# A change to a kernel

A Trainium2 kernel in raw Bass. Each change is traced through the code before it is run; then its result is given, and at the end why.

## The inputs

From the reference program:

~~~python
D_MODEL = 1024
BATCH = 1
SEQ = 256
DEPTH = 1
HEAD_DIM = 64
FOX_HEADS = 8
NSA_HEADS = 8
NSA_KV_HEADS = 2
CMP_BLOCK = 32
CMP_STRIDE = 16
CMP_HIDDEN = 256
SLC_BLOCK = 64
SLC_TOPK = 16
WINDOW = 512
Q_BLOCK = 128
N_GROUPS = 4
EXPERTS_PER_GROUP = 4
N_EXPERTS = N_GROUPS * EXPERTS_PER_GROUP
TOP_K_IN_GROUP = 2
D_EXPERT = 512
RMS_EPS = 1e-6
NEG_INF = -1e30
FORCE_SCORE = 1e4
FOX_W = FOX_HEADS * HEAD_DIM
NSA_W = NSA_HEADS * HEAD_DIM
NSA_KV_W = NSA_KV_HEADS * HEAD_DIM
IN_COLS = (FOX_W, FOX_W, FOX_W, FOX_HEADS,
           NSA_W, NSA_KV_W, NSA_KV_W, NSA_KV_W, NSA_KV_W, NSA_KV_W, NSA_KV_W, 3 * NSA_HEADS,
           D_MODEL, D_MODEL)
D_IN = sum(IN_COLS)
DEPTH_2 = 2
EXPAND = 2
MIX_WIDTH = EXPAND * D_MODEL
HG_WIDTH = MIX_WIDTH // 2
HG_HEAD_DIM = 128
HG_HEADS = HG_WIDTH // HG_HEAD_DIM
HG_CHUNK = 64
ATT_WIDTH = MIX_WIDTH - HG_WIDTH
ATT_HEAD_DIM = 64
ATT_HEADS = ATT_WIDTH // ATT_HEAD_DIM
ATT_KV_HEADS = max(1, ATT_HEADS // 8)
WINDOW_2 = 128
def setup_inputs(seed=0):
    out = dict(first_inputs(seed))
    for name, value in second_inputs(seed + 1).items():
        if name != "x":
            out[name + "_2"] = value
    return out
def setup_inputs(seed=0):
    import zlib
    import numpy as np
    out = dict(_drawn_inputs(seed))
    spreads = {}
    factors = {'norm_mix_g': 3.344,
     'fox_q_g': 8.0,
     'fox_k_g': 8.0,
     'nsa_q_g': 8.0,
     'nsa_k_g': 8.0,
     'cmp_k_pos': 3.819,
     'b_group': 22.898,
     'b_router': 30.946,
     'lb_param_2': 50.584,
     'sinks_2': 21.055,
     'cmp_v_pos': 5.132,
     'norm_ffn_g': 3.996,
     'g_pre_2': 4.814,
     'g_post_2': 7.105,
     'g_head_2': 7.11}
    for name, (base, spread) in spreads.items():
        noise = np.random.default_rng([zlib.crc32(name.encode()), seed]).standard_normal(out[name].shape)
        drawn = base * np.exp(spread * noise) if base else spread * noise
        out[name] = jnp.asarray(drawn.astype(out[name].dtype))
    for name, factor in factors.items():
        out[name] = (out[name] * factor).astype(out[name].dtype)
    return out
~~~

## The kernel

This version passes the check below. Parts that the changes do not touch are left out, as marked.

~~~python
from contextlib import ExitStack
import numpy as np
import concourse.bass as bass
from concourse import mybir
from concourse.alu_op_type import AluOpType as ALU
ACT = mybir.ActivationFunctionType
F32 = mybir.dt.float32
F32R = mybir.dt.float32r
U32 = mybir.dt.uint32
I32 = mybir.dt.int32
AX = mybir.AxisListType.X
P = 128
S = 256
TT = S // P
D = 1024
KT = D // P
# ... lines 17 to 34 left out
AHEAD = 9
# ... lines 36 to 62 left out
T_Z, T_GATE, T_UP, T_OUT, T_MOE, T_L2 = 0, 24, 40, 48, 56, 248
# ... lines 64 to 166 left out
        self.engine, self.seen = engine, {}
    def wait_ge(self, sem, n):
        if n > self.seen.get(sem.name, 0):
            self.engine.wait_ge(sem, n)
            self.seen[sem.name] = n
# ... lines 172 to 183 left out
def build(nc, panels, x_in, prm_in, lay_in, pre_in, post_in, head_in, c1_in, c2_in, out):
    ctx = ExitStack()
    with ctx:
        V, A, T, G = nc.vector, nc.scalar, nc.tensor, nc.gpsimd
# ... lines 188 to 200 left out
        g_in, ident, x_tok = head[:, 0:KT], head[:, KT:KT + P], head[:, KT + P:KT + P + TT * D]
# ... lines 202 to 224 left out
        scr = sb("scr", 2048)
        stat = sb("stat", 1024)
# ... lines 227 to 239 left out
        ps = ctx.enter_context(nc.psum_tensor("ps", [P, 8, 512], F32))
        def bank(b, n=1):
            return ps[:, b, :] if n == 1 else ps[:, b:b + n, :].rearrange("p a b -> p (a b)")
        def prmc(name, a=0, b=None):
            lo, hi = PRM[name]
            return prm[:, lo + a:(hi if b is None else lo + b)]
        def c1(name):
            return cst[:, C1[name][0]:C1[name][1]]
# ... lines 248 to 275 left out
        ld_x, ld_x1, ld_prm, ld_c1, ld_lay, ld_c2, ld_pre, ld_post, st_out = (
            sem("ld_" + n) for n in ("x", "x1", "prm", "c1", "lay", "c2", "pre", "post", "out"))
# ... lines 278 to 283 left out
        dve_step, act_step, pool_step = sem("dve_step"), sem("act_step"), sem("pool_step")
        norm_sq, norm_ms, norm_rs, norm_x, norm_T, norm_hi, norm_lo = (
            sem("norm_" + n) for n in ("sq", "ms", "rs", "x", "T", "hi", "lo"))
        ffn_mm, ffn_sq, ffn_ms, ffn_rs, ffn_x, ffn_T, ffn_hi, ffn_lo = (
            sem("ffn_" + n) for n in ("mm", "sq", "ms", "rs", "x", "T", "hi", "lo"))
        x_new = sem("x_new")
# ... lines 290 to 302 left out
        logit_mm, logit_T, route_mm, soft_in, soft_e, own, rank_mm, flagged, chosen, weights, sel_T, sel_out, row_mm, rows = (
            sem(n) for n in ("logit_mm", "logit_T", "route_mm", "soft_in", "soft_e", "own", "rank_mm", "flagged", "chosen", "weights",
                             "sel_T", "sel_out", "row_mm", "rows"))
        rs_hi, rs_lo, comb_mm, comb = sem("rs_hi"), sem("rs_lo"), sem("comb_mm"), sem("comb")
# ... lines 307 to 321 left out
        dv, ac, po = Steps(dve_step), Steps(act_step), Steps(pool_step)
# ... lines 323 to 349 left out
        def tt(o, a, b, op):
            return V.tensor_tensor(o, a, b, op)
# ... lines 352 to 392 left out
        lg = small3(20)
        e16 = lg[:, :, 4:20].rearrange("p a (g j) -> p a g j", g=4)
        ge, gr, goh, gm, gi = small3(4), small(2), small3(4), small(2), small(2)
# ... lines 396 to 398 left out
        lg_T = buf_c[0:64, 0:TT * S]
# ... lines 400 to 409 left out
        pick_hi, pick_lo = zin_r[:, 0:TT * D], zin_r[:, TT * D:2 * TT * D]
# ... lines 411 to 426 left out
        def sp_program():
# ... lines 428 to 443 left out
            for a in range(TT):
                sp.wait_ge(x_new, 14 + 2 * a)
                nc.sync.dma_start(out[0, a * P:(a + 1) * P, :], x3[:, a, :]).then_inc(st_out, 16)
            sp.wait_ge(st_out, 32)
        def pe_program():
# ... lines 449 to 452 left out
            def turn128(o, a, n=P):
                return T.transpose(o, a, ident[0:n, 0:n])
# ... lines 455 to 613 left out
            def values(job):
# ... lines 615 to 622 left out
                for kt in range(2):
                    for e in range(2):
                        half, cc = slice(e * HD, (e + 1) * HD), c + e * HD
# ... lines 626 to 629 left out
            def compress(step):
                if step < 2:
# ... lines 632 to 636 left out
                    for a in range(TT):
                        m = turn128(ps[:, 7, a * P:(a + 1) * P], z3[:, a, zc:zc + P])
# ... lines 639 to 652 left out
                elif step == 5:
                    pe.wait_ge(cmp_a, 1)
                    for i in range(2):
                        m = turn128(ps[:, 7, i * P:(i + 1) * P], scr[:, i * P:(i + 1) * P])
                elif step == 6:
                    pe.wait_ge(cmp_v, 3)
                    pe.wait_ge(ld_prm, 16)
                    for c in range(2):
                        w2 = prmc(("w2_k", "w2_v")[c])
                        for i in range(2):
                            m = T.matmul(ps[0:64, 7, c * 64:(c + 1) * 64],
                                         scr[:, 512 + (2 * i + c) * 64:512 + (2 * i + c + 1) * 64],
                                         w2[:, i * 64:(i + 1) * 64], start=i == 0, stop=i == 1)
                elif step == 7:
                    pe.wait_ge(cmp_n, 1)
                    m = turn128(ps[0:64, 7, 0:64], scr[0:64, 768:832], 64)
# ... lines 669 to 674 left out
                elif step < 11:
# ... lines 676 to 679 left out
                    for r in range(PAIRS):
                        c = 1024 + (a * 4 + r) * 64
                        m = turn128(ps[0:64, (7, 2)[a], r * P:(r + 1) * P], scr[:, c:c + 64])
                else:
                    a = step - 11
                    pe.wait_ge(cmp_a, 3 + a)
                    m = T.matmul(ps[:, (7, 3)[a], :], vc_bd, scr[0:64, a * 512:(a + 1) * 512], start=True, stop=True)
# ... lines 687 to 701 left out
                m.then_inc(taken, 1)
            def op_rows(k, a):
                return hi3[:, k, a * P:(a + 1) * P], lo3[:, k, a * P:(a + 1) * P]
            def out_take(t, rows_at, k, start, stop):
                w = weights_of(t)
                for h in range(2):
# ... lines 708 to 716 stand in the diff
                            m = mm3(ps[:, 4 + 2 * a + h, :], op_rows(k, a), w[h], False, k == KT - 1)
                        if a == 1:
                            m.then_inc(taken, 1)
                    if a == 0:
                        m.then_inc(ffn_mm, 1)
# ... lines 722 to 758 stand in the diff
                                pe.wait_ge(rows, k - 3)
                            for y in (pick_hi, pick_lo):
                                m = T.matmul(ps[:, 3 + k % 4, :], y[:, a * D + k * P:a * D + (k + 1) * P],
                                             sel_r[:, a * 512:(a + 1) * 512], start=a == 0 and y is pick_hi,
                                             stop=a == 1 and y is pick_lo)
                            if a == 1:
# ... lines 765 to 772 left out
            def select_turns(i):
                pe.wait_ge(sel_out, i)
                for f in range(2):
                    for a in range(TT):
                        c = (a * 4 + 2 * i + f) * P
                        m = turn128(ps[:, 7, f * S + a * P:f * S + (a + 1) * P], sel[:, c:c + P])
                m.then_inc(sel_T, 1)
            def hidden_turn(e):
# ... lines 781 to 785 left out
                for k in range(4):
                    c = e % 2 * 512 + k * P
                    m = turn128(ps[:, 6, k * P:(k + 1) * P], hid[:, c:c + P])
                m.then_inc(hid_T, 1)
            def expert(t):
                g, r = divmod(t - T_MOE, MOE_TAKES)
# ... lines 792 to 819 left out
            def full_pass():
                for a in range(TT):
                    pe.wait_ge(f_x, 8 * a)
                    pe.wait_ge(f_add, 2 * a)
                    for k in range(KT):
                        m = turn128(ps[:, 4 + k // 4, k % 4 * P:(k % 4 + 1) * P], scr[:, a * D + k * P:a * D + (k + 1) * P])
                    m.then_inc(f_T, 1)
                    pe.wait_ge(f_x, 8 * (a + 1))
                    for n, (e, m_) in enumerate(full_order):
                        o, n_e = a * len(full_order) + n, a * N_EXP + e
                        pe.wait_ge(f_ld, 32 * (o + 1))
                        if m_ < 2:
# ... lines 832 to 838 left out
                            if m_ == 1:
                                pe.wait_ge(f_hid, n_e + 1)
                                pe.wait_ge(f_gate, n_e + 1)
                                for k in range(4):
                                    m = turn128(ps[:, 4, k * P:(k + 1) * P], full_h[:, k * P:(k + 1) * P])
# ... lines 844 to 1014 left out
        def dve_program():
            fed = [0]
            def feed(n):
                for p in pieces[fed[0]:n]:
                    if p.hi == "dve":
                        dve.wait_ge(*landed(p.load, p.part))
                        dve.wait_ge(taken, p.free)
                        V.tensor_copy(hi_of(p), raw_of(p)).then_inc(w_hi_done["dve"], 1)
                    if p.lo == "dve":
                        dve.wait_ge(w_hi_done[p.hi], p.hi_count)
                        tt(lo_of(p), raw_of(p), hi_of(p).bitcast(F32), ALU.subtract).then_inc(w_lo_done["dve"], 1)
                fed[0] = max(fed[0], n)
            def settle():
                dve.wait_ge(dv.sem, dv.n)
# ... lines 1029 to 1031 left out
            def norm_scale(a):
                dve.wait_ge(norm_rs, a + 1)
                for c in range(2):
                    o = slice(a * D + c * 512, a * D + (c + 1) * 512)
                    ts(scr[:, o], x_tok[:, o], stat[:, 2 + a:3 + a], None, ALU.mult).then_inc(norm_x, 1)
            def norm_los(a, c):
                dve.wait_ge(ld_x, 16)
                for k in range(4 * c, 4 * c + 4):
                    dve.wait_ge(norm_hi, k // 2 * 2 + 2 if a == 0 else KT + k // 4 * 4 + 4)
                    V.scalar_tensor_tensor(lo3[:, k, a * P:(a + 1) * P], norm_at(a, k),
                                           g_in[:, k:k + 1], hi3[:, k, a * P:(a + 1) * P].bitcast(F32), ALU.mult,
                                           ALU.subtract).then_inc(norm_lo, 1)
# ... lines 1044 to 1087 left out
            def log_in(_):
# ... lines 1089 to 1092 left out
                tt(lf, lx, la, ALU.subtract).then_inc(forget, 1)
                dve.wait_ge(po.sem, 2)
                by_pair = [y.rearrange("p (a r e) -> p a e r", a=TT, e=2) for y in (lx, la)]
                tt(fx.rearrange("p (a e r) -> p a e r", a=TT, e=2)[:, :, :, 0:4], *by_pair, ALU.subtract).then_inc(forget, 1)
            def fox_k_(_):
                for i in range(2):
                    dve.wait_ge(side_T, 3 + i)
                    ts(fox_k[:, i * 512:(i + 1) * 512], ps[:, 4 + i, :], prmc("fk_g"), None, ALU.mult).then_inc(side, 1)
# ... lines 1101 to 1103 left out
            def lower(_):
# ... lines 1105 to 1109 left out
                tt(e_l, lbp, m_both, ALU.subtract).then_inc(bound_x, 1)
# ... lines 1111 to 1115 left out
                tt(gw, gw, bc(prmc("g_ffn"), 20), ALU.mult).then_inc(route_w, 1)
                dve.wait_ge(route_hi, 1)
                tt(wr3[:, :, 32:52], gw, wr3[:, :, 0:20].bitcast(F32), ALU.subtract).then_inc(route_lo, 1)
# ... lines 1119 to 1136 left out
                tt(kf_l, e_l, fl_l, ALU.subtract).then_inc(bounds, 1)
            def nsa_side(n):
                kind = SIDES[n][1]
                dve.wait_ge(side_T, 6 + n)
                if kind == "q":
                    c = n // 2 * 512
                    ts(buf_b[:, c:c + 512], ps[:, side_bank(n), :], prmc("nq_g"), HD ** -0.5, ALU.mult, ALU.mult).then_inc(side, 1)
                else:
                    ts(win_k if kind == "window" else slc_k, ps[:, side_bank(n), 0:S], prmc("nk_g"), None, ALU.mult).then_inc(side, 1)
# ... lines 1146 to 1200 left out
            def values_out(job):
                o = value_of(job)
                dve.wait_ge(value_mm, job + (2 if ends(job) == 0 else 1))
                if job < FOX_JOBS:
                    hi, lo = fox_rows(job)
                    dve.wait_ge(value_hi, job + 1)
                    tt(lo, o, hi.bitcast(F32), ALU.subtract).then_inc(value_out, 1)
# ... lines 1208 to 1226 left out
            def up_split(_):
                for r in range(PAIRS):
                    dve.wait_ge(up_hi, r + 1)
                    o = operand(1024 + r * S, S)
                    tt(tm(o[1]), z3[:, :, ZNQ + r * P:ZNQ + (r + 1) * P], tm(o[0].bitcast(F32)),
                       ALU.subtract).then_inc(up_lo, 1)
            def att_split(arg):
                l, a = arg
                for h in range(2):
                    dve.wait_ge(split_hi, 4 * l + 2 * a + h + 1)
                    c = ZQA + h * 512
                    tt(att_lo[:, a, c:c + 512], zb3[:, a, c:c + 512],
                       att_hi[:, a * D + h * 512:a * D + (h + 1) * 512].bitcast(F32), ALU.subtract).then_inc(split_lo, 1)
            def cmp_weigh(_):
                sc3 = scr[:, 1024:1536].rearrange("p (h n) -> p h n", n=CMP_PAD)
# ... lines 1242 to 1244 left out
                dv(V.tensor_reduce(sm, sc3, AX, ALU.add))
                settle()
                dv(V.reciprocal(sm, sm))
# ... lines 1248 to 1251 left out
                dv(tt(fc3, fc3, bc(c1("any"), 8), ALU.mult))
                settle()
                tt(sc3, sc3, bc(fc, CMP_PAD), ALU.mult).then_inc(cmp_f, 1)
            def compress(step):
# ... lines 1256 to 1261 left out
                elif step == 2:
                    dve.wait_ge(cmp_v, 2)
                    dve.wait_ge(cmp_z, 2)
                    for c in range(2):
                        pos = prmc(("pos_k", "pos_v")[c])
# ... lines 1267 to 1272 left out
                elif step == 5:
                    dve.wait_ge(cmp_mm, 5)
                    V.tensor_copy(scr[:, 512:768], ps[:, 7, 0:256]).then_inc(cmp_v, 1)
                elif step == 6:
                    kcn, sq, ss = scr[0:64, 768:832], scr[0:64, 832:896], stat[0:64, 288:289]
# ... lines 1278 to 1284 left out
                    dv(V.tensor_reduce(ss, sq, AX, ALU.add))
# ... lines 1286 to 1289 left out
                elif step == 7:
                    dve.wait_ge(cmp_mm, 7)
                    for g in range(2):
                        i = ts(kc_bd[g * HD:(g + 1) * HD, g * 32:(g + 1) * 32], ps[0:64, 7, g * 32:(g + 1) * 32],
                               prmc("nk_g")[0:64, :], None, ALU.mult)
                    i.then_inc(cmp_v, 1)
                elif step == 8:
                    sc = scr[:, 1024:1536]
# ... lines 1298 to 1300 left out
                    tt(sc, ps[:, 7, :], c1("cmp"), ALU.add).then_inc(cmp_v, 1)
                    dve.wait_ge(cmp_v, 6)
                    dv(V.tensor_reduce(mx, sc3, AX, ALU.max))
                    settle()
                    tt(sc3, sc3, bc(mx, CMP_PAD), ALU.subtract).then_inc(cmp_s, 1)
# ... lines 1306 to 1311 left out
                    cmp_sums[0] += 1
            def ffn_sum(a):
                if a == 0:
                    dve.wait_ge(ffn_mm, 1)
                else:
                    dve.wait_ge(taken, T_MOE)
# ... lines 1318 to 1326 stand in the diff
                    ts(scr[:, o], x_tok[:, o], stat[:, 2 + a:3 + a], None, ALU.mult).then_inc(ffn_x, 1)
            def ffn_lo_(a):
                for c in range(2):
                    dve.wait_ge(ffn_hi, 2 * a + c + 1)
                    tt(lo3[:, 4 * c:4 * c + 4, a * P:(a + 1) * P], ps[:, 2 + 2 * a + c, :].rearrange("p (k t) -> p k t", k=4),
                       hi3[:, 4 * c:4 * c + 4, a * P:(a + 1) * P].bitcast(F32), ALU.subtract).then_inc(ffn_lo, 1)
# ... lines 1333 to 1343 stand in the diff
                    settle()
                    tt(e_, src, bc(smx, 4), ALU.subtract).then_inc(soft_in, 1)
                    dve.wait_ge(soft_e, n)
                    dv(V.tensor_reduce(r, e_, AX, ALU.add))
                    settle()
                    dv(V.reciprocal(r, r))
                def top1(src, oh, m, i_):
                    dv(V.tensor_reduce(m, src, AX, ALU.max))
                    settle()
                    dv(tt(oh, src, bc(m, 4), ALU.is_equal))
                    settle()
                    dv(tt(oh, oh, first, ALU.mult))
                    settle()
# ... lines 1357 to 1373 stand in the diff
                settle()
                for a in range(TT):
                    if a == 1:
                        dv(V.scalar_tensor_tensor(rank[:, 4:8], ps[:, 1, 8:12], -1.0, rank[:, 4:8], ALU.mult, ALU.add))
                        settle()
# ... lines 1379 to 1385 stand in the diff
                settle()
                dv(ts(over, over, 0.0, None, ALU.max))
                settle()
                dv(V.tensor_reduce(most, over, AX, ALU.max))
                settle()
                V.tensor_copy(flag[:, 0:1], most).then_inc(flagged, 1)
                dv(tt(pg, gm, gr, ALU.mult))
                dv(tt(sel4, e16, bc(goh, 4), ALU.mult))
                settle()
                dv(V.tensor_reduce(ein, sel4.rearrange("p a g j -> p a j g"), AX, ALU.add))
# ... lines 1396 to 1410 left out
                dv(V.reciprocal(msum, msum))
# ... lines 1412 to 1419 left out
                for a in range(TT):
                    tt(comb2.rearrange("p (a g j) -> p a g j", a=TT, g=4)[:, a, :, :], bc(goh[:, a, :], 4),
                       oh1[:, a, :].unsqueeze(1).to_broadcast([P, 4, 4]), ALU.mult).then_inc(weights, 1)
            def hidden_lo(e):
                dve.wait_ge(hid_hi, e + 1)
                o = operand(1024 + e % 2 * 512, 512)
                tt(o[1], ps[:, 6, :], o[0].bitcast(F32), ALU.subtract).then_inc(hid_lo, 1)
            def expert_out(t):
                g, r = divmod(t - T_MOE, MOE_TAKES)
# ... lines 1429 to 1434 left out
                if t == T_MOE + 4:
# ... lines 1436 to 1445 left out
                if kind == "down" and j == 3 and i == 3:
                    for h in range(2):
                        dve.wait_ge(group_hi, 2 * g + h + 1)
                        tt(out_lo[g][:, h * 512:(h + 1) * 512], ps[:, 4 + h, :],
                           out_hi[:, g * D + h * 512:g * D + (h + 1) * 512].bitcast(F32),
                           ALU.subtract).then_inc(group_out, 1)
# ... lines 1452 to 1472 left out
            def combine():
                def row_sum(b):
                    dve.wait_ge(back_mm, b + 1)
                    xs = x_tok[:, b * 512:(b + 1) * 512]
                    tt(xs, xs, ps[:, b, :], ALU.add).then_inc(x_new, 1)
# ... lines 1478 to 1597 left out
            def hg_turn(arg):
                l, j = arg
                for b in (2 * j, 2 * j + 1):
                    dve.wait_ge(back_hi, 4 * l + b + 1)
                    o = operand(b * 512, 512)
                    V.scalar_tensor_tensor(o[1], ps[:, b, :], lay_of(l, 0, 1), o[0].bitcast(F32), ALU.mult,
                                           ALU.subtract).then_inc(back_lo, 1)
            def y_part(l, a, h):
# ... lines 1606 to 1608 left out
                tt(scr[:, b * 512:(b + 1) * 512], ps[:, 4 + b, :], post[:, h * 512:(h + 1) * 512], ALU.mult).then_inc(tail_y, 1)
# ... lines 1610 to 1617 left out
            def y_add(l, a):
                dve.wait_ge(tail_y, 4 * l + 2 * a + 2)
                dve.wait_ge(tail_rs, 2 * l + a + 1)
                for h in range(2):
                    c = slice((2 * a + h) * 512, (2 * a + h + 1) * 512)
                    V.scalar_tensor_tensor(x_tok[:, c], scr[:, c], stat[:, 1012 + a:1013 + a], x_tok[:, c], ALU.mult,
                                           ALU.add).then_inc(x_new, 1)
# ... lines 1625 to 1628 left out
            def pre_scale(l, a):
                dve.wait_ge(ld_pre, 16 * (l + 1))
                dve.wait_ge(pre_rs, 2 * l + a + 1)
                for h in range(2):
                    c = slice((2 * a + h) * 512, (2 * a + h + 1) * 512)
                    V.scalar_tensor_tensor(scr[:, c], x_tok[:, c], stat[:, 4 + a:5 + a], g_row[:, h * 512:(h + 1) * 512],
                                           ALU.mult, ALU.mult).then_inc(pre_x, 1)
            def pre_los(l, a, c):
                dve.wait_ge(pre_hi, 4 * l + 2 * a + c + 1)
                tt(lo3[:, 4 * c:4 * c + 4, a * P:(a + 1) * P], ps[:, 4 + 2 * a + c, :].rearrange("p (k t) -> p k t", k=4),
                   hi3[:, 4 * c:4 * c + 4, a * P:(a + 1) * P].bitcast(F32), ALU.subtract).then_inc(pre_lo, 1)
# ... lines 1640 to 1651 left out
            def ahead(t):
                steps(t)
                feed(fed_at(t))
# ... lines 1655 to 1660 left out
            feed(2)
            norm_los(0, 0)
            feed(4)
            norm_los(0, 1)
            feed(8)
# ... lines 1666 to 1670 left out
            for t in range(T_Z, T_GATE):
# ... lines 1672 to 1678 left out
                if t == T_Z + 13:
                    behind(t)
                    feed(2 * t + AHEAD)
                    continue
                if t != T_Z + 10:
                    feed(2 * t + AHEAD)
# ... lines 1685 to 1688 left out
            for t in range(T_UP, T_OUT):
# ... lines 1690 to 1699 left out
                if which:
                    dve.wait_ge(out_free[b], 13 + i // 2)
                    tt(g[0], g[0], g[1], ALU.add).then_inc(mix, 1)
                    for n in ((i,) if i < 2 else (2, 3) if i == 3 else ()):
                        dve.wait_ge(mix_hi, n + 1)
                        o = operand(n * 512, 512)
                        tt(o[1], gates[:, 2 * n * S:(2 * n + 2) * S], o[0].bitcast(F32), ALU.subtract).then_inc(mix_lo, 1)
                behind(t)
# ... lines 1708 to 1721 stand in the diff
            for t in range(T_MOE, T_L2):
                feed(2 * t + AHEAD)
                expert_out(t)
            dve.wait_ge(flagged, 1)
            more = V.value_load(flag[0:1, 0:1], min_val=0, max_val=S)
            crowded(dve, "dve", more, far, full_pass)
            combine()
            for l in range(LAYERS):
# ... lines 1730 to 1746 left out
                feed(2 * t1 + 2)
                pre_sum(l + 1, 0)
                feed(2 * t1 + 3)
                pre_scale(l + 1, 0)
                feed(2 * t1 + 6)
# ... lines 1752 to 1757 left out
                feed(2 * t1 + 7)
                pre_sum(l + 1, 1)
                feed(2 * t1 + 8)
                pre_scale(l + 1, 1)
                feed(2 * t1 + 9)
                for c in range(2):
                    pre_los(l + 1, 1, c)
        def act_program():
            fed = [0]
            def copy(o, a, scale=1.0):
                return A.activation(o, a, ACT.Copy, scale=scale)
            def feed(n):
                for p in pieces[fed[0]:n]:
                    if p.hi == "act":
                        act.wait_ge(*landed(p.load, p.part))
                        act.wait_ge(taken, p.free)
                        copy(hi_of(p), raw_of(p)).then_inc(w_hi_done["act"], 1)
                fed[0] = max(fed[0], n)
            def norm_square(a):
                act.wait_ge((ld_x, ld_x1)[a], 16)
                A.activation(scr[:, a * D:(a + 1) * D], x3[:, a, :], ACT.Square,
                             accum_out=stat[:, a:a + 1]).then_inc(norm_sq, 1)
            def norm_his(a, c):
                for k in range(4 * c, 4 * c + 4):
                    act.wait_ge(norm_T, k // 2 + 1 if a == 0 else 4 + k // 4 + 1)
                    copy(hi3[:, k, a * P:(a + 1) * P], norm_at(a, k), g_in[:, k:k + 1]).then_inc(norm_hi, 1)
# ... lines 1784 to 1789 left out
            def lower(_):
                e_l = stat[:, 768:784]
                act.wait_ge(route_w, 1)
                copy(wr3[:, :, 0:20], prmc("w_route").rearrange("p (k n) -> p k n", k=KT)).then_inc(route_hi, 1)
# ... lines 1794 to 1810 left out
            def turn_out_(job):
                act.wait_ge(turn_mm, job + 1)
                act.wait_ge(value_mm, job - 1)
                copy(pt_of(job).rearrange("p (e c) -> p e c", e=2), ps[:, 4:6, 0:384]).then_inc(turn_out, 1)
# ... lines 1815 to 1825 left out
            def qf_on(arg):
# ... lines 1827 to 1829 left out
                c = slice(j * 1024, (j + 1) * 1024)
# ... lines 1831 to 1836 left out
            def values_out(job):
                if job < FOX_JOBS:
                    act.wait_ge(value_mm, job + 1)
                    copy(fox_rows(job)[0], value_of(job)).then_inc(value_hi, 1)
            def up_split(_):
                act.wait_ge(cmp_v, 8)
                for r in range(PAIRS):
                    act.wait_ge(value_out, 9 + r)
                    copy(tm(op_hi[:, 1024 + r * S:1024 + (r + 1) * S]),
                         z3[:, :, ZNQ + r * P:ZNQ + (r + 1) * P]).then_inc(up_hi, 1)
            def att_split(arg):
                l, a = arg
                act.wait_ge(value_out, L1_JOBS + SWA_PAIRS * (l + 1))
                for h in range(2):
                    c = ZQA + h * 512
                    copy(att_hi[:, a * D + h * 512:a * D + (h + 1) * 512], zb3[:, a, c:c + 512]).then_inc(split_hi, 1)
            def compress(step):
                if step == 4:
                    act.wait_ge(side, 9)
                    act.wait_ge(cmp_mm, step)
                    A.activation(scr[:, 0:256], ps[:, 7, 0:256], ACT.Gelu_apprx_tanh).then_inc(cmp_a, 1)
                elif step == 8:
                    act.wait_ge(cmp_s, 1)
                    A.activation(scr[:, 1024:1536], scr[:, 1024:1536], ACT.Exp).then_inc(cmp_a, 1)
                elif step in (9, 10):
# ... lines 1862 to 1864 left out
                    copy(scr[0:64, a * 512:(a + 1) * 512], ps[0:64, (7, 2)[a], :]).then_inc(cmp_a, 1)
            def expert_rows(g, h):
                if g == 0:
                    act.wait_ge(rows, 2 * h + 2)
                else:
                    act.wait_ge(taken, T_MOE + MOE_TAKES * (g - 1) + UP_AT[3] + 4)
                c = g * 1024 + h * 256
                copy(op_hi[:, h * 256:(h + 1) * 256], rows_in[:, c:c + 256]).then_inc(xg_hi, 1)
            def ffn_square(a):
                act.wait_ge(x_new, 2 * a + 2)
                A.activation(buf_d[:, a * D:(a + 1) * D], x_tok[:, a * D:(a + 1) * D], ACT.Square,
                             accum_out=stat[:, a:a + 1]).then_inc(ffn_sq, 1)
            def ffn_his(a):
                for c in range(2):
                    act.wait_ge(ffn_T, 2 * a + c + 1)
                    copy(hi3[:, 4 * c:4 * c + 4, a * P:(a + 1) * P],
                         ps[:, 2 + 2 * a + c, :].rearrange("p (k t) -> p k t", k=4)).then_inc(ffn_hi, 1)
            def pick_his(a):
                for c in range(2):
                    o = slice(a * D + c * 512, a * D + (c + 1) * 512)
                    act.wait_ge(ffn_x, 2 * a + c + 1)
                    copy(pick_hi[:, o], scr[:, o]).then_inc(rs_hi, 1)
# ... lines 1887 to 1897 stand in the diff
                        expert_rows(0, k // 2)
            def hidden_hi(e):
                act.wait_ge(hid_T, e + 1)
                c = 1024 + e % 2 * 512
                copy(op_hi[:, c:c + 512], ps[:, 6, :]).then_inc(hid_hi, 1)
            def expert_out(t):
                g, r = divmod(t - T_MOE, MOE_TAKES)
# ... lines 1905 to 1917 left out
                if kind == "down" and j == 3 and i == 3:
                    act.wait_ge(taken, t + 1)
                    for h in range(2):
                        copy(out_hi[:, g * D + h * 512:g * D + (h + 1) * 512], ps[:, 4 + h, :]).then_inc(group_hi, 1)
                if t - T_MOE in SELECT_AT:
                    n = SELECT_AT.index(t - T_MOE)
                    act.wait_ge(sel_T, n + 1)
                    copy(selT_r[:, n * 512:(n + 1) * 512], ps[:, 7, :]).then_inc(sel_out, 1)
# ... lines 1926 to 1929 left out
            def full_pass():
                for a in range(TT):
                    for k in range(KT):
                        act.wait_ge(f_T, a + 1)
                        copy(full_x[:, k * P:(k + 1) * P], ps[:, 4 + k // 4, k % 4 * P:(k % 4 + 1) * P],
                             prmc("g_ffn", k, k + 1)).then_inc(f_x, 1)
                    for n, (e, m) in enumerate(full_order):
# ... lines 1937 to 1945 left out
                        elif m == 1:
                            act.wait_ge(f_turn, n_e + 1)
                            copy(full_hT, ps[:, 4, :]).then_inc(f_hidT, 1)
            def level(arg):
# ... lines 1950 to 1956 left out
                for b in range(P >> lv):
                    rows = slice(2 * m * b, 2 * m * b + m)
                    i = copy(am_of(j)[rows, :, 2 * m * b + m:2 * m * (b + 1)], got[rows, :, b, :])
                i.then_inc(upper, 1)
            def cross(arg):
                l, j = arg
                act.wait_ge(cross_mm, 2 * l + j + 1)
                copy(buf_a[:, j * 512:(j + 1) * 512], ps[:, 2 + j, :]).then_inc(upper, 1)
            def hgrn_values(arg):
                l, j = arg
                act.wait_ge(hg_mm, 2 * l + j + 1)
                for a in range(TT):
                    copy(zb3[:, a, ZI + j * 512:ZI + (j + 1) * 512], ps[:, 2 + a, :]).then_inc(hg_out, 1)
                if l == 0 and j == 1:
                    nc.scalar.dma_start(g_row, pre_in[1].partition_broadcast(P)).then_inc(ld_pre, 16)
            def hg_turn(arg):
                l, j = arg
                for b in (2 * j, 2 * j + 1):
                    act.wait_ge(back_T, 4 * l + b + 1)
                    copy(op_hi[:, b * 512:(b + 1) * 512], ps[:, b, :], lay_of(l, 0, 1)).then_inc(back_hi, 1)
# ... lines 1977 to 1984 left out
            def pre_squares(l, a):
                for h in range(2):
                    b = 2 * a + h
                    act.wait_ge(x_new, 4 * (l + 1) + b + 1)
                    A.activation(buf_d[:, b * 512:(b + 1) * 512], x_tok[:, b * 512:(b + 1) * 512], ACT.Square,
                                 scale=D ** -0.5, accum_out=stat[:, b:b + 1]).then_inc(pre_sq, 1)
            def pre_his(l, a):
                for c in range(2):
                    act.wait_ge(pre_T, 4 * l + 2 * a + c + 1)
                    copy(hi3[:, 4 * c:4 * c + 4, a * P:(a + 1) * P],
# ... lines 1995 to 2003 left out
            def ahead(t):
                feed(fed_at(t))
# ... lines 2006 to 2016 left out
            feed(2)
            norm_his(0, 0)
            feed(4)
            norm_his(0, 1)
            feed(8)
# ... lines 2022 to 2028 left out
            for t in range(T_Z, T_GATE):
                feed(2 * t + AHEAD)
                steps(t, "turn_out")
                i, step = divmod(t, 4)
                if step == (3 if i else 0):
# ... lines 2034 to 2036 left out
                    copy(z3[:, 0, n * 512:n * 512 + cols], ps[:, 0, 0:cols]).then_inc(out_free[0], 1)
                steps(t, "scores_out")
                behind(t)
            for t in range(T_GATE, T_UP):
# ... lines 2041 to 2043 left out
                if f:
                    c = (4 * n + 2 * b) * S
                    act.wait_ge(taken, t + 1)
                    copy(gates[:, c:c + 512], ps[:, b, :]).then_inc(out_free[b], 1)
                behind(t)
            for t in range(T_UP, T_OUT):
                which, i = divmod(t - T_UP, 4)
                ahead(t)
                if which:
                    for n in ((i,) if i < 2 else (2, 3) if i == 3 else ()):
                        act.wait_ge(mix, n + 1)
                        if n >= 2:
                            act.wait_ge(taken, T_OUT)
                        copy(op_hi[:, n * 512:(n + 1) * 512], gates[:, 2 * n * S:(2 * n + 2) * S]).then_inc(mix_hi, 1)
                behind(t)
# ... lines 2059 to 2071 stand in the diff
                feed(2 * t + AHEAD)
                expert_out(t)
            act.wait_ge(flagged, 1)
            more = A.value_load(flag[0:1, 0:1], min_val=0, max_val=S)
            crowded(act, "act", more, far, full_pass)
            for l in range(LAYERS):
                t0, tok = T_L2 + L2_TAKES * l, TOK_L1 + TOK_L2 * l
                act.wait_ge(ld_lay, 32)
                if l == 0:
                    pre_squares(0, 0)
                    feed(2 * T_L2 + AHEAD)
# ... lines 2083 to 2085 left out
                act.wait_ge(x_new, 4 * l + 8)
                nc.scalar.dma_start(post, post_in[l].partition_broadcast(P)).then_inc(ld_post, 16)
                for t in range(t0, t0 + L2_TAKES - 3):
                    ahead(t)
                    r = t - t0
                    if r in (3, 7, 9, 37, 41):
                        c, n = {3: (ZQA, 512), 7: (ZQA + 512, 512), 9: (ZKA, 256), 37: (ZI, 512), 41: (ZI + 512, 512)}[r]
                        if r > 3:
                            act.wait_ge(tok_mm, tok + (7, 9, 37, 41).index(r) + 2)
                            copy(zb3[:, 0, c:c + n], ps[:, 0, 0:n]).then_inc(out_free[0], 1)
                        act.wait_ge(taken, t + 1)
                        copy(zb3[:, 1, c:c + n], ps[:, 1, 0:n]).then_inc(out_free[1], 1)
                    elif L_ZA <= r < L_QF and (r - L_ZA) % 2:
# ... lines 2099 to 2101 left out
                        copy(za[:, n * 512:(n + 1) * 512], ps[:, n % 2, :]).then_inc(out_free[n % 2], 1)
                    elif L_QF <= r < L_IH and (r - L_QF) % 2:
# ... lines 2104 to 2107 left out
                        copy((Q if n < 4 else K)[:, c:c + 512], ps[:, b, :]).then_inc(out_free[b], 1)
# ... lines 2109 to 2117 left out
                if l + 1 == LAYERS:
                    feed(2 * t1)
                    y_squares(l, 1)
                    return
                feed(2 * t1 + 3)
                pre_squares(l + 1, 0)
                feed(2 * t1 + 6)
                pre_his(l + 1, 0)
                y_squares(l, 1)
                feed(2 * t1 + 8)
                pre_squares(l + 1, 1)
                feed(2 * t1 + 9)
                pre_his(l + 1, 1)
        def pool_program():
            fed = [0]
            def feed(n):
                for p in pieces[fed[0]:n]:
                    if p.lo == "pool":
                        pool.wait_ge(w_hi_done[p.hi], p.hi_count)
                        G.tensor_tensor(lo_of(p), raw_of(p), hi_of(p).bitcast(F32),
                                        ALU.subtract).then_inc(w_lo_done["pool"], 1)
                fed[0] = max(fed[0], n)
# ... lines 2140 to 2156 left out
            def expert_rows(g, h):
# ... lines 2158 to 2160 left out
                G.tensor_tensor(o[1], rows_in[:, c:c + 256], o[0].bitcast(F32), ALU.subtract).then_inc(xg_lo, 1)
# ... lines 2162 to 2179 left out
            feed(5)
            for t in range(T_Z, T_OUT):
                feed(2 * t + AHEAD)
                behind(t)
            for t in range(T_OUT, T_MOE):
                feed(2 * t + AHEAD)
# ... lines 2186 to 2191 stand in the diff
                G.tensor_tensor(pick_lo[:, o], scr[:, o], pick_hi[:, o].bitcast(F32), ALU.subtract).then_inc(rs_lo, 1)
            for h in range(4):
                expert_rows(0, h)
            for t in range(T_MOE, T_L2):
                feed(2 * t + AHEAD)
                g, r = divmod(t - T_MOE, MOE_TAKES)
# ... lines 2198 to 2201 left out
            for l in range(LAYERS):
                for t in range(T_L2 + L2_TAKES * l, T_L2 + L2_TAKES * (l + 1)):
                    feed(2 * t + AHEAD)
# ... lines 2205 to 2238 left out
def shape_constants():
# ... lines 2240 to 2258 left out
    fold = np.tile(np.eye(32, 20), (4, 1))
    c1 = np.concatenate([ntri, causal, dist_, *cmp_, *any_, first, np.broadcast_to(np.arange(P), (P, P)), fold], 1).astype(f)
# ... lines 2261 to 2270 left out
    assert c1.shape[1] == C1_W and c2.shape[1] == C2_W
    return c1, c2
# ... lines 2273 to 2351 left out
~~~

## The check

Each version is built for the chip and then run in the instruction-level simulator with its race detector on. The run must end, and the outputs must be finite and agree with the reference within bounds. A version can fail by a data race, a semaphore race, a deadlock, NaN or inf, wrong values, a read of memory that it has not written, or a refusal by the build. The simulator fills memory that was never written with NaN and refuses most reads of bytes that still belong to an earlier tile. The race detector takes semaphore waits and drains, with what follows from them, as order. Queue order serves between TensorE's matmuls and transposes, except in the row-tile case below; on another engine it does not order a compute instruction's write after an earlier compute instruction's read, whatever the distance. It also counts as data races, when nothing orders them, two engines on one PSUM bank and 32-partition quadrant, reads included; two matmuls from different row tiles of one tiling mode into one bank and quadrant; and two Pool instructions in which different Q7 cores both read or both write the same 16 partitions, the cores being counted from each operand's start partition. A wait on an engine's compute instruction covers its earlier compute instructions. Most reads of SBUF or PSUM bytes last written under another tensor's name are refused, padding included.

## Change 1, to the kernel above

~~~diff
--- before.py
+++ after.py
@@ -708,9 +708,18 @@
                     for a in range(TT):
                         m = mm3(ps[:, 4 + 2 * a + h, :], rows_at(k, a), w[h], start, stop)
                 m.then_inc(taken, 1)
+            def ffn_turns(a):
+                for c in range(2):
+                    pe.wait_ge(x_new, 2 * a + c + 1)
+                    for i in range(4):
+                        o = a * D + (4 * c + i) * P
+                        m = turn128(ps[:, 2 + 2 * a + c, i * P:(i + 1) * P], x_tok[:, o:o + P])
+                    m.then_inc(ffn_T, 1)
             def last_takes_1():
                 for a in range(TT):
                     for k in range(KT - 4, KT):
+                        if a == 1 and k == KT - 2:
+                            ffn_turns(0)
                         w = weights_of(T_MOE - KT + k)
                         pe.wait_ge(mix_lo, k // 2 + 1)
                         for h in range(2):
@@ -722,37 +731,34 @@
             def idle_products(n, b):
                 for _ in range(n):
                     T.matmul(ps[:, b, :], wr[:, 0:P], wr[:, :], start=True, stop=True)
+            def fold(a):
+                pe.wait_ge(logit_T, a + 1)
+                for y in range(2):
+                    m = T.matmul(ps[:, 7 - 6 * a, 64:84], lg_T[:, a * S + y * P:a * S + (y + 1) * P],
+                                 c1("fold")[0:64, :], start=y == 0, stop=y == 1)
+                m.then_inc(route_mm, 1)
             def route():
                 pe.wait_ge(route_lo, 1)
                 for a in range(TT):
                     if a:
-                        idle_products(4, 1)
-                    for c in range(2):
-                        pe.wait_ge(ffn_x, 2 * a + c + 1)
-                        for i in range(4):
-                            o = a * D + (4 * c + i) * P
-                            m = turn128(ps[:, 2 + 2 * a + c, i * P:(i + 1) * P], scr[:, o:o + P])
-                        m.then_inc(ffn_T, 1)
-                    idle_products(4, a)
+                        ffn_turns(1)
+                        fold(0)
+                        idle_products(1, 6)
                     for k in range(KT):
                         pe.wait_ge(ffn_lo, 2 * a + k // 4 + 1)
                         m = T.matmul(ps[0:64, 0, a * S:(a + 1) * S], wr3[:, k, :], op_both[:, :, k, a * P:(a + 1) * P],
                                      start=k == 0, stop=k == KT - 1)
                     m.then_inc(logit_mm, 1)
-                for a in range(TT):
-                    pe.wait_ge(logit_T, a + 1)
-                    for y in range(2):
-                        m = T.matmul(ps[:, 1, 64 + a * 20:64 + (a + 1) * 20], lg_T[:, a * S + y * P:a * S + (y + 1) * P],
-                                     c1("fold")[0:64, :], start=y == 0, stop=y == 1)
-                m.then_inc(route_mm, 1)
+                idle_products(2, 6)
+                fold(1)
                 idle_products(6, 0)
                 pe.wait_ge(own, 1)
                 T.matmul(ps[:, 1, 0:8], ntri[:, 0:P], goh2, start=True, stop=True)
                 T.matmul(ps[:, 1, 8:16], ntri[:, P:2 * P], goh2, start=True, stop=True).then_inc(rank_mm, 1)
-                idle_products(4, 0)
-                pe.wait_ge(rs_lo, 4)
+                idle_products(5, 0)
                 for k0 in (0, 4):
                     for a in range(TT):
+                        pe.wait_ge(rs_lo, 2 * (a + 1))
                         pe.wait_ge(chosen, 4 * (a + 1))
                         for k in range(k0, k0 + 4):
                             if k0 and a == 0:
@@ -1318,9 +1324,10 @@
                 for b in (2 * a, 2 * a + 1):
                     xs = x_tok[:, b * 512:(b + 1) * 512]
                     tt(xs, xs, ps[:, 4 + b, :], ALU.add).then_inc(x_new, 1)
-            def ffn_scale(a):
+            def ffn_mean(a):
                 dve.wait_ge(ffn_sq, a + 1)
                 rstd_in(stat[:, 2 + a:3 + a], stat[:, a:a + 1], D).then_inc(ffn_ms, 1)
+            def ffn_scale(a):
                 dve.wait_ge(ffn_rs, a + 1)
                 for c in range(2):
                     o = slice(a * D + c * 512, a * D + (c + 1) * 512)
@@ -1333,11 +1340,10 @@
             def logit_out(a):
                 dve.wait_ge(logit_mm, a + 1)
                 V.tensor_copy(lg_T[:, a * S:(a + 1) * S], ps[0:64, 0, a * S:(a + 1) * S]).then_inc(logit_T, 1)
-            def pick_los(a):
-                for c in range(2):
-                    o = slice(a * D + c * 512, a * D + (c + 1) * 512)
-                    dve.wait_ge(rs_hi, 2 * a + c + 1)
-                    tt(pick_lo[:, o], scr[:, o], pick_hi[:, o].bitcast(F32), ALU.subtract).then_inc(rs_lo, 1)
+            def pick_los(c):
+                o = slice(c * 512, (c + 1) * 512)
+                dve.wait_ge(rs_hi, c + 1)
+                tt(pick_lo[:, o], scr[:, o], pick_hi[:, o].bitcast(F32), ALU.subtract).then_inc(rs_lo, 1)
             def route():
                 def softmax4(src, e_, r, n):
                     dv(V.tensor_reduce(smx, src, AX, ALU.max))
@@ -1357,17 +1363,14 @@
                     dv(V.tensor_reduce(i_, oh, AX, ALU.max))
                     settle()
                     return tt(oh, oh, bc(i_, 4), ALU.is_equal)
-                dve.wait_ge(route_mm, 1)
-                dv(tt(lg, ps[:, 1, 64:104].rearrange("p (a n) -> p a n", a=TT),
-                      prmc("b_route").unsqueeze(1).to_broadcast([P, TT, 20]), ALU.add))
+                for a in range(TT):
+                    dve.wait_ge(ffn_rs, a + 1)
+                    dve.wait_ge(route_mm, a + 1)
+                    dv(V.scalar_tensor_tensor(lg[:, a, :], ps[:, 7 - 6 * a, 64:84], stat[:, 2 + a:3 + a],
+                                              prmc("b_route"), ALU.mult, ALU.add))
                 settle()
                 top1(lg[:, :, 0:4], goh, smx, gi).then_inc(own, 1)
                 tt(ge, lg[:, :, 0:4], bc(smx, 4), ALU.subtract).then_inc(soft_in, 1)
-                dve.wait_ge(soft_e, 1)
-                dv(V.tensor_reduce(gm, ge, AX, ALU.max))
-                dv(V.tensor_reduce(gr, ge, AX, ALU.add))
-                settle()
-                dv(V.reciprocal(gr, gr))
                 dve.wait_ge(rank_mm, 1)
                 dve.wait_ge(own, 1)
                 dv(ts(rank, ps[:, 1, 0:8], -1.0, -1.0, ALU.mult, ALU.add))
@@ -1379,7 +1382,12 @@
                     for i in range(4 * a, 4 * a + 4):
                         ts(sel_r[:, i * P:(i + 1) * P], c1("slot"), rank[:, i:i + 1], goh2[:, i:i + 1], ALU.is_equal,
                            ALU.mult).then_inc(chosen, 1)
-                feed(2 * (T_MOE - 1) + AHEAD)
+                feed(2 * (T_MOE - 2) + AHEAD)
+                dve.wait_ge(soft_e, 1)
+                dv(V.tensor_reduce(gm, ge, AX, ALU.max))
+                dv(V.tensor_reduce(gr, ge, AX, ALU.add))
+                settle()
+                dv(V.reciprocal(gr, gr))
                 dv(ts(over, ps[:, 1, 8:12], -1.0, -float(P), ALU.mult, ALU.add))
                 settle()
                 dv(V.scalar_tensor_tensor(over, ps[:, 1, 12:16], -1.0, over, ALU.mult, ALU.add))
@@ -1708,14 +1716,15 @@
             for t in range(T_OUT, T_MOE - 3):
                 feed(2 * t + AHEAD)
             ffn_sum(0)
+            ffn_mean(0)
             ffn_scale(0)
-            feed(2 * (T_MOE - 3) + AHEAD)
+            ffn_lo_(0)
+            pick_los(0)
             ffn_sum(1)
-            ffn_lo_(0)
-            ffn_scale(1)
-            pick_los(0)
             logit_out(0)
             ffn_lo_(1)
+            pick_los(1)
+            ffn_mean(1)
             logit_out(1)
             route()
             far = V.mark_branch_hint_location()
@@ -1887,11 +1896,12 @@
             def route():
                 act.wait_ge(soft_in, 1)
                 A.activation(ge, ge, ACT.Exp).then_inc(soft_e, 1)
+                feed(2 * (T_MOE - 1) + AHEAD)
                 for k in range(KT):
                     act.wait_ge(row_mm, k + 1)
                     copy(rin[:, k, :, :], ps[:, 3 + k % 4, :].rearrange("p (g n) -> p g n", g=4),
                          prmc("g_ffn", k, k + 1)).then_inc(rows, 1)
-                    if k == 2:
+                    if k == 3:
                         act.wait_ge(soft_in, 2)
                         A.activation(pe_, pe_, ACT.Exp).then_inc(soft_e, 1)
                     if k % 2:
@@ -2059,13 +2069,17 @@
             for t in range(T_OUT, T_MOE - 3):
                 feed(2 * t + AHEAD)
             ffn_square(0)
+            ffn_his(0)
+            pick_his(0)
             feed(2 * (T_MOE - 3) + AHEAD)
-            ffn_his(0)
+            ffn_his(1)
             ffn_square(1)
-            pick_his(0)
-            ffn_his(1)
+            feed(2 * (T_MOE - 2) + AHEAD)
+            act.wait_ge(ffn_rs, 2)
+            for c in range(2):
+                o = slice(D + c * 512, D + (c + 1) * 512)
+                copy(scr[:, o], x_tok[:, o], stat[:, 3:4]).then_inc(ffn_x, 1)
             pick_his(1)
-            feed(2 * (T_MOE - 1) + AHEAD)
             route()
             far = A.mark_branch_hint_location()
             for t in range(T_MOE, T_L2):
@@ -2186,6 +2200,8 @@
             for a in range(TT):
                 pool.wait_ge(ffn_ms, a + 1)
                 rstd_pow(stat[:, 2 + a:3 + a]).then_inc(ffn_rs, 1)
+            pool.wait_ge(soft_in, 1)
+            pool.wait_ge(rs_lo, 2)
             for c in range(2):
                 o = slice(D + c * 512, D + (c + 1) * 512)
                 pool.wait_ge(rs_hi, 3 + c)
~~~

### Trace

1. Hunks in order.
- PE: `ffn_turns(a)` is new. It transposes `x_tok` into banks 2+2a and 3+2a, waits `x_new`, and increments `ffn_T`. Its a=0 call sits inside `last_takes_1`.
- PE: `fold(a)` goes to bank 7 (a=0) or bank 1 (a=1), columns 64:84. The idle products move, and `rs_lo` waits are split 2/4.
- DVE: `ffn_mean` is split from `ffn_scale`. `pick_los(c)` covers a=0 only.
- DVE `route`: logits become `ps * rstd + b_route`, and `route_mm` is waited per a. The group softmax reductions move below the feed, which shrinks to T_MOE-2.
- DVE sequence: reordered, one feed removed.
- ACT `route`: gains a feed; the second Exp moves to k==3.
- ACT sequence: reordered. ACT writes `scr` for a=1 and increments `ffn_x`.
- Pool: waits `soft_in` 1 and `rs_lo` 2 before its `pick_lo` work.

2. Does `ffn_turns(0)` read finished x? It waits `x_new` 1 and 2, which `ffn_sum(0)` increments after `ffn_mm` 1. PE gives `ffn_mm` at the end of the a=0 half, before a=1, k=6. DVE has by then finished the feed for t=T_MOE-4, reaching 2*T_MOE+1, which covers both pieces of the last take. No PE/DVE cycle arises here. Banks 2 and 3 are outside the open groups in banks 6 and 7.

3. Does early `ffn_his(0)` overwrite rows still wanted by the out takes? It writes `hi3[..., 0:128]`. The running a=1 products read `op_rows(k, 1)`, columns 128:256. PE's a=0 reads precede `ffn_T`. `ffn_lo_(0)` has the same split. For a=1, `ffn_T` 3 follows the last out product on PE, and matmuls complete in order.

4. PSUM for a=1. `ffn_turns(1)` writes banks 4 and 5, whose readers in `ffn_sum(0)` ended at `x_new` 2. It waits 3 and 4, so `ffn_sum(1)` has also read banks 6 and 7. Therefore `fold(0)` in bank 7 and `idle_products(1, 6)` meet no DVE read.
- Bank 0: `fold(0)` waits `logit_T` 1 before the a=1 logits are written. `fold(1)` waits `logit_T` 2 before `idle_products(6, 0)`.
- Bank 1: DVE reads 64:84 after `route_mm` 2. The rank products wait `own` 1, which depends on that read through `settle`.
- Bank 7: no printed PE write occurs between `route_mm` 1 and `own`.
- Row products use banks 3, 4, 5 and 6; `ffn_lo` 4 has been waited for.
- ACT and DVE share banks 2 to 5 one after the other, because DVE waits `ffn_hi` 2a+c+1.

5. Accumulation. Each fold is two adjacent matmuls, start at y=0 and stop at y=1, with nothing between them in the bank. The start of a=1 in bank 0 clears bits, not the a=0 data, as the Trainium skill's PSUM page states. That data has already been copied out.

6. Values. Old logits were (x*rstd)·w + b. New ones are (x·w)*rstd + b. `gw` already carries `g_ffn`. The hi/lo split is relative to x, so unscaled x keeps its precision. Shapes: `lg[:, a, :]`, `ps[:, 7 - 6 * a, 64:84]` and `prmc("b_route")` are all [128, 20]. The scalar is [128, 1] in SBUF and only one tensor input is in PSUM, so the operation is legal. `stat` 2 and 3 come from Pool, and `ffn_rs` a+1 is waited.

7. ACT's new write of `scr[:, 1024:2048]` waits `ffn_rs` 2. That implies DVE's `ffn_mean(1)` and so `ffn_sum(1)`, and through `taken` T_MOE all earlier PE work. It reads `x_tok` and `stat[:, 3:4]`, both complete. Its next reader, `pick_his(1)`, waits `ffn_x` 3 and 4. Pool reads `scr` after `rs_hi` 3+c, later in the same ACT chain. Copy with a pointer scale is already used for `g_in`.

8. Semaphores with two incrementers.
- `ffn_x`: DVE gives 1 and 2. ACT waits for 2 in `pick_his(0)` before giving 3 and 4.
- `rs_lo`: PE now waits at 2, so could a Pool increment meet it? `pool.wait_ge(rs_lo, 2)` precedes Pool's pair, so values 1 and 2 are DVE's alone.
- `soft_in` 1 and 2 are DVE's.

9. Waits round the loop.
- ACT: square(0), his(0), pick_his(0), feed, his(1), square(1), feed, `ffn_rs` 2.
- DVE: sum(0), mean(0), scale(0), lo(0), pick(0), sum(1), logit(0), lo(1), pick(1), mean(1), logit(1), route.
- `ffn_sq` 2 needs his(1), which needs `ffn_turns(1)`, which needs `x_new` 4 and `ffn_lo` 2: no return edge.
- `fold(0)` needs `logit_T` 1, given before lo(1).
- DVE's `route` reaches `soft_in` 1 without `ffn_x` 3, so Pool and ACT proceed. `rs_lo` 4 follows.
- ACT's k==3 wait for `soft_in` 2 needs DVE only. DVE waits there for `soft_e` 1, given earlier. PE needs only `rows` 1 to 4 for k=4..7, and k=3 has given `rows` 4.

10. Could the moved ACT feed starve Pool? Pool feeds to 2*(T_MOE-1)+9 = 2*T_MOE+7 before `ffn_rs` 1, and waits `w_hi_done[p.hi]`. ACT now stands at 2*T_MOE+1 when `pick_his(0)` waits `ffn_x` 1, which needs `ffn_rs` 1. A pool-lo, act-hi piece at index 2*T_MOE+1 or +2 would close a cycle.
In the passing order ACT stood at 2*T_MOE+3 under the same dependence, so pieces +3 to +6 cannot be pool-lo. Pieces +1 and +2 are decided by the omitted piece assignment. That neighbourhood makes a pool-free stretch plausible, but the printed lines do not settle it.

11. DVE's shortened feed. It ends at 2*T_MOE+5, and ACT has fed to that same value before `route`. The rest comes in the T_MOE loop. Reuse of raw buffers depends on omitted lines.

12. Moved reductions. `gm` and `gr` wait `soft_e` 1, and the reciprocal of `gr` is followed by several `settle()` calls before `tt(gm, gr)`. `over` reads bank 1 while PE writes banks 3 to 6. `pick_los(0)` and `pick_his(0)` now write `zin_r` during the a=1 out takes, whose printed operands are `hi3`, `lo3` and weights.

13. Weighing. No race, wrong value or illegal operand appears. The riskiest new access is the shared `rs_lo` threshold of 2, closed by `pool.wait_ge(rs_lo, 2)`. The residual danger is the feed cycle of step 10, which needs an assignment not printed. The expected result is a pass, with deadlock the leading alternative.

Verdict before the run: it passes the check (chance of passing: 77 in 100).

### Result

The version passed the check. It also gave the right result on a Trainium2 chip.

## Why change 1 passed

A near version failed with a data race:

~~~text
PsumBankConflict: PSUM bank conflict (core 0): PE WRITE(ps) and the earlier DVE READ(ps) both use PSUM bank 1, partitions 0-31, and nothing orders them: the earlier instruction is DVE instruction #413 and engine PE is only synchronized with DVE instructions through #412.
[cut]
~~~

From that version to this one:

~~~diff
--- before.py
+++ after.py
@@ -735,5 +735,5 @@
                 pe.wait_ge(logit_T, a + 1)
                 for y in range(2):
-                    m = T.matmul(ps[:, 1, 64 + a * 20:64 + (a + 1) * 20], lg_T[:, a * S + y * P:a * S + (y + 1) * P],
+                    m = T.matmul(ps[:, 7 - 6 * a, 64:84], lg_T[:, a * S + y * P:a * S + (y + 1) * P],
                                  c1("fold")[0:64, :], start=y == 0, stop=y == 1)
                 m.then_inc(route_mm, 1)
@@ -1367,5 +1367,5 @@
                     dve.wait_ge(ffn_rs, a + 1)
                     dve.wait_ge(route_mm, a + 1)
-                    dv(V.scalar_tensor_tensor(lg[:, a, :], ps[:, 1, 64 + 20 * a:84 + 20 * a], stat[:, 2 + a:3 + a],
+                    dv(V.scalar_tensor_tensor(lg[:, a, :], ps[:, 7 - 6 * a, 64:84], stat[:, 2 + a:3 + a],
                                               prmc("b_route"), ALU.mult, ALU.add))
                 settle()
~~~

The tightest place is the logit fold, now signalled once per `a`. DVE issues `logit_out(1)`, then in `route` reads the `fold(0)` result after `route_mm` 1. PE's `fold(1)` waits only for `logit_T` 2, which `logit_out(1)` gives before that read. So DVE's a=0 read and PE's `fold(1)` write are unordered.

`ps[:, 7 - 6 * a, 64:84]` keeps this right: the read is in bank 7, the write in bank 1. The a=1 read waits for `route_mm` 2. The next PE writes to bank 1, the rank products, wait for `own` 1, which DVE gives after both reads and a `settle()`.

The near version kept both folds in bank 1, at columns 64 and 84. Its message names a PE write and DVE read #413 in bank 1, with PE synchronized only through #412. Likely #412 is the `logit_out(1)` copy, #413 the a=0 `scalar_tensor_tensor`, and the write `fold(1)`. Disjoint columns do not help: the Trainium skill's PSUM page counts a conflict per bank and quadrant, and so does the stated check.

Before the change, both folds also used bank 1, but the single `route_mm` increment followed both, and DVE's one read waited for it. The near version on a chip: not run.

The trace in hindsight. The forecast was right. Step 4 decided it, placing `fold(0)` in bank 7, `fold(1)` in bank 1, and closing each bank's next write. It did not say that DVE's a=0 read can overlap `fold(1)`, the overlap for which the banks were split, and step 13 named `rs_lo` as the riskiest access instead. Steps 10 and 11 rested on left-out lines: the piece assignment and the raw buffer reuse. The pass settles step 10's doubt: no feed cycle closes at pieces 2*T_MOE+1 and 2*T_MOE+2. It also shows that the shortened DVE feed and ACT's later feed do not stall this build.

To carry over. When one completion signal for two PSUM results is split so that the first can be read early, check that the second result's matmul writes another bank, or waits for that read; other columns of the same bank and quadrant do not suffice.
